# A change to a kernel

A Trainium2 kernel in Tile for eight cores. Each change is traced through the code before it is run; then its result is given, and at the end why.

## The inputs

From the reference program:

~~~python
D_MODEL = 1024
BATCH = 1
SEQ = 1024
DEPTH = 2
N_META = 16
CONV_WIDTH = 4
NORM_EPS = 1e-6
RG_WIDTH = 2 * D_MODEL
RG_BLOCK = 256
RG_BLOCKS = RG_WIDTH // RG_BLOCK
RG_C = 8.0
DN_HEAD_DIM = 128
DN_QK_HEADS = D_MODEL // DN_HEAD_DIM
DN_V_HEADS = 2 * DN_QK_HEADS
DN_QK_WIDTH = DN_QK_HEADS * DN_HEAD_DIM
DN_V_WIDTH = DN_V_HEADS * DN_HEAD_DIM
DN_CONV_CH = 2 * DN_QK_WIDTH + DN_V_WIDTH
DN_PROJ = DN_CONV_CH + DN_V_WIDTH + 4 * DN_V_HEADS
CHUNK = 64
N_A_LAYERS = (DEPTH + 1) // 2
N_B_LAYERS = DEPTH // 2
kernel_name = "hybrid_rglru_gdn_meta_encoder"
_drawn_inputs = setup_float32
def setup_float32(seed: int = 0) -> dict:
    key = jax.random.key(0)
    ks = jax.random.split(key, 16)
    nrm = jax.random.normal
    f32 = jnp.float32
    a0 = jax.random.uniform(ks[8], (N_A_LAYERS, 2, RG_WIDTH), f32, 0.9, 0.999)
    dt = jax.random.uniform(ks[13], (N_B_LAYERS, 2, DN_V_HEADS), f32, 0.001, 0.1)
    return {
        "x": nrm(ks[0], (BATCH, SEQ, D_MODEL), f32),
        "meta_tokens": nrm(ks[1], (N_META, D_MODEL), f32),
        "norm_w": 1.0 + 0.1 * nrm(ks[2], (DEPTH, 2, D_MODEL), f32),
        "rg_w_in": nrm(ks[3], (N_A_LAYERS, D_MODEL, 2 * RG_WIDTH), f32) * D_MODEL ** -0.5,
        "rg_conv_w": nrm(ks[4], (N_A_LAYERS, CONV_WIDTH, RG_WIDTH), f32) * CONV_WIDTH ** -0.5,
        "rg_conv_b": 0.01 * nrm(ks[5], (N_A_LAYERS, RG_WIDTH), f32),
        "rg_gate_w": nrm(ks[6], (N_A_LAYERS, 2, 2, RG_BLOCKS, RG_BLOCK, RG_BLOCK), f32) * RG_BLOCK ** -0.5,
        "rg_gate_b": 0.1 * nrm(ks[7], (N_A_LAYERS, 2, 2, RG_BLOCKS, RG_BLOCK), f32),
        "rg_lambda": jnp.log(a0) - jnp.log1p(-a0),
        "rg_w_out": nrm(ks[9], (N_A_LAYERS, RG_WIDTH, D_MODEL), f32) * RG_WIDTH ** -0.5,
        "dn_w_in": nrm(ks[10], (N_B_LAYERS, D_MODEL, DN_PROJ), f32) * D_MODEL ** -0.5,
        "dn_conv_w": nrm(ks[11], (N_B_LAYERS, CONV_WIDTH, DN_CONV_CH), f32) * CONV_WIDTH ** -0.5,
        "dn_a_log": jnp.log(jax.random.uniform(ks[12], (N_B_LAYERS, 2, DN_V_HEADS), f32, 1.0, 16.0)),
        "dn_dt_bias": jnp.log(jnp.expm1(dt)),
        "dn_norm_w": 1.0 + 0.1 * nrm(ks[14], (N_B_LAYERS, DN_HEAD_DIM), f32),
        "dn_w_out": nrm(ks[15], (N_B_LAYERS, DN_V_WIDTH, D_MODEL), f32) * DN_V_WIDTH ** -0.5,
    }
def setup_float32(seed=0):
    import zlib
    import numpy as np
    out = dict(_drawn_inputs(seed))
    spreads = {}
    factors = {}
    for name, (base, spread) in spreads.items():
        noise = np.random.default_rng([zlib.crc32(name.encode()), seed]).standard_normal(out[name].shape)
        drawn = base * np.exp(spread * noise) if base else spread * noise
        out[name] = __import__('jax').numpy.asarray(drawn.astype(out[name].dtype))
    for name, factor in factors.items():
        out[name] = (out[name] * factor).astype(out[name].dtype)
    return out
def setup_inputs():
    return {k: jnp.asarray(v).astype(jnp.bfloat16) for k, v in setup_float32(0).items()}
~~~

## The kernel

This version passes the check below. Parts that the changes do not touch are left out, as marked.

~~~python
from concourse import mybir, bass
from concourse.kernels.custom_comms.mesh import tile_mesh_allgather_device, tile_mesh_alltoall_device
BF = mybir.dt.bfloat16
F32 = mybir.dt.float32
A = mybir.AluOpType
AF = mybir.ActivationFunctionType
G8 = [list(range(8))]
R8 = ("core_a", "core_b", "hbm")
EPS = 1e-6
T = 1040
TOKCH = [(0, 400), (400, 384), (784, 256)]
def input_shard_spec():
# ... lines 13 to 21 left out
def bc(ap, n, axis):
    ap = ap.unsqueeze(axis)
    shape = list(ap.shape)
    shape[axis] = n
    return ap.broadcast_to(shape)
class Act:
# ... lines 28 to 32 left out
    def phase(self, name):
        f = self.s.preload_act_table_set(name)
        for i in self.seen + ([self.fence] if self.fence is not None else []):
            self.tc.add_manual_dep(f.ins, i.ins.name, self.info, reason="activation phase")
        self.seen, self.fence = [], f
    def activation(self, out, in_, func, **kw):
        i = self.s.activation(out, in_, func, **kw)
        if func in self.TABLED:
            if self.fence is not None:
                self.tc.add_manual_dep(i.ins, self.fence.ins.name, self.info, reason="activation phase")
            self.seen.append(i)
        return i
    def __getattr__(self, n):
        return getattr(self.s, n)
LNEXP, TANHEXP, SQRT, SILU = "natural_log_exp_and_others", "exp_and_others", "sqrt_and_others", "silu_and_others"
def kernel(tc, ins, outs):
    nc = tc.nc
    V, P, PE, SY = nc.vector, nc.gpsimd, nc.tensor, nc.sync
    S = Act(tc)
# ... lines 52 to 58 left out
    with es:
        cst = es.enter_context(tc.sbuf_pool(name="cst", bufs=1))
        def ctile(shape, dt, name):
            return cst.tile(shape, dt, name=name)
        kq = ctile([128, 2, T], BF, "kq")
        vv = ctile([128, 2, T], BF, "vv")
        zb = ctile([128, 2, 1024], BF, "zb")
        h1t = ctile([128, 1024], F32, "h1t")
        gg = ctile([128, 9, 4], BF, "gg")
        be = ctile([128, 9, 4], BF, "be")
# ... lines 69 to 76 left out
        wB = wtile([128, 8, 776], BF, "wB")
        wab = wtile([128, 8, 8], BF, "wab")
        dgB = wtile([128, 4, 4, 128], BF, "dgB")
        ag = [wtile([128, 8, 4, 130], BF, f"ag{i}") for i in range(2)]
# ... lines 81 to 90 left out
        gw = pa.tile([128, 2, 2, 2, 256], BF, name="gw")
# ... lines 92 to 97 left out
        xc = pa.tile([128, 2, T], BF, name="xc")
# ... lines 99 to 102 left out
        SY.dma_start(out=xm[:], in_=meta[:, :])
# ... lines 104 to 126 left out
        o_cw, o_cb, o_gb, o_lam, o_nw, o_dq, o_dk, o_dv, o_dn = off
        win = ins["rg_w_in"][0]
        SY.dma_start(out=w1[:, :, 0:256], in_=win[:, bass.ds(pid * 256, 256)].rearrange("(k p) n -> p k n", p=128))
        SY.dma_start(out=w1[:, :, 256:512], in_=win[:, bass.ds(pid * 256 + 2048, 256)].rearrange("(k p) n -> p k n", p=128))
        SY.dma_start(out=xin[1][:], in_=x[512:1024, :].rearrange("(t p) d -> p t d", p=128))
        SY.dma_start(out=gw[:], in_=ins["rg_gate_w"][0].rearrange("d g n (k p) m -> p (d g n k) m", p=128).rearrange("p (d g k) m -> p d g k m", d=2, g=2))
        SY.dma_start(out=xo[:], in_=x[bass.ds(pid * 128, 128), :])
        SY.dma_start(out=mo[:], in_=meta[bass.ds(pid * 2, 2), :])
# ... lines 135 to 137 left out
        for dst, src, n in ((0, pid * 128, 128), (128, pid * 128 + 1024, 128), (256, pid * 256 + 2048, 256), (512, pid * 256 + 4096, 256)):
            SY.dma_start(out=wB[:, :, dst:dst + n], in_=dwi[:, bass.ds(src, n)].rearrange("(k p) n -> p k n", p=128))
        for j in range(4):
            SY.dma_start(out=wab[:, :, 2 * j:2 * j + 2], in_=dwi[:, bass.ds(pid * 2 + 6144 + 16 * j, 2)].rearrange("(k p) n -> p k n", p=128), allow_slow_non_contiguous=True)
        albf = ctile([128, 8], BF, "albf")
        S.dma_start(out=albf[:, 0:4], in_=ins["dn_a_log"].rearrange("a d h -> a (d h)").broadcast_to([128, 4]))
        S.dma_start(out=albf[:, 4:8], in_=ins["dn_dt_bias"].rearrange("a d h -> a (d h)").broadcast_to([128, 4]))
        ones = ctile([128, 128], BF, "ones")
        P.memset(ones[:], 1.0)
        def sel(o, i, pat, base, cm, op=A.is_ge, fill=0.0):
            P.affine_select(out=o, in_=i, pattern=pat, compare_op=op, fill=fill, base=base, channel_multiplier=cm)
        ident = ctile([128, 128], BF, "ident")
        sel(ident[:], ones[:], [[-1, 128]], 0, 1, op=A.is_equal)
        identf = ctile([128, 128], F32, "identf")
        V.tensor_copy(identf[:], ident[:])
        epsb = ctile([128, 1], F32, "epsb")
        V.memset(epsb[:], EPS)
# ... lines 155 to 160 stand in the diff
        sel(msf[:], ones[:], [[-1, 128]], -1, 1)
        sel(msb[:], ones[:], [[1, 128]], -1, -1)
        sel(uif[:], ones[:], [[1, 128]], 0, -1)
        sel(uib[:], ones[:], [[-1, 128]], 0, 1)
        ngm = ctile([128, 4, 128], BF, "ngm")
        V.tensor_scalar(ngm[:, 0:2, :], bc(msf[:], 2, 1), -30000.0, None, A.mult)
        V.tensor_scalar(ngm[:, 2:4, :], bc(msb[:], 2, 1), -30000.0, None, A.mult)
        um = ctile([128, 2, 128], BF, "um")
# ... lines 169 to 175 stand in the diff
            sel(t[:], o3, [[-b, nb], [0, b]], 0, 1)
            sel(t[:], t[:], [[b, nb], [0, b]], b - 1, -1)
            bd[b] = t[:].rearrange("p n b -> p (n b)")
# ... lines 179 to 186 stand in the diff
        psA = esa.enter_context(tc.psum_pool(name="psA", bufs=1))
        psY = ExitStack()
        def mmA(name):
            return psA.tile([128, 512], F32, name=name, tag="mm", bufs=5)
        def col(i):
            return pc[:, i:i + 1]
        with tc.psum_pool(name="psT", bufs=1) as psT:
            def params():
                pT = psT.tile([128, 8, 128], BF, name="pT", tag="tp", bufs=3)
                PE.transpose(pT[:, 0, 0:71], prow[:], ident[0:71, 0:71])
                V.tensor_copy(pc[:], pT[:, 0, 0:71])
                for h in range(2):
                    for k in range(8):
                        V.tensor_scalar(w1[:, k, 256 * h:256 * h + 256], w1[:, k, 256 * h:256 * h + 256], col(o_nw + k), None, A.mult)
            sqx = px.tile([128, 8, 400], BF, name="sqx")
            groups = ((0, 1, 2, 3), (4, 5, 6), (7, 8))
            for gi, (g0, gn) in enumerate(TOKCH):
                for t in groups[gi]:
                    if t == 0:
                        src, n, t0 = xm[:], 16, 0
                    else:
                        src, n, t0 = xin[(t - 1) // 4][:, (t - 1) % 4, :], 128, 16 + 128 * (t - 1)
# ... lines 209 to 218 left out
                pp = mmA("pp")
# ... lines 220 to 233 left out
        with tc.sbuf_pool(name="sA", bufs=1, reuse_waits="tile") as sA, tc.sbuf_pool(name="wkA", bufs=2, reuse_waits="tile") as wkA:
# ... lines 235 to 238 left out
            hgb = sA.tile([128, 8], F32, name="hgb")
# ... lines 240 to 248 left out
            csh = sA.tile([128, 4], F32, name="csh")
            cs1 = sA.tile([128, 4], F32, name="cs1")
# ... lines 251 to 253 left out
            P.memset(xb[:, :, T + 1:T + 3], 0.0)
            def proj(m, evac):
                for (t0, n) in TOKCH:
                    pp = mmA("pp")
                    for k in range(8):
                        PE.matmul(pp[:, 0:n], lhsT=w1[:, k, 128 * m:128 * m + 128], rhs=xT[:, k, t0:t0 + n], start=(k == 0), stop=(k == 7))
                    evac(pp, t0, n)
            for c in range(2):
                proj(c, lambda pp, t0, n: V.tensor_tensor(xb[:, c, 1 + t0:1 + t0 + n], pp[:, 0:n], rsx[:, t0:t0 + n], A.mult))
            for k in range(8):
                V.tensor_scalar(wB[:, k, 0:768], wB[:, k, 0:768], col(o_nw + 16 + k), None, A.mult)
            V.tensor_tensor(wab[:], wab[:], bc(pc[:, o_nw + 16:o_nw + 24], 8, 2), A.mult)
            S.phase(TANHEXP)
            for c in range(2):
                for (t0, n) in TOKCH:
# ... lines 269 to 313 stand in the diff
                    h = wkA.tile([128, T], BF, name=f"h{d}")
                    if d == 0:
                        V.tensor_tensor_scan(h[:], av[:], ti[:], 0.0, A.mult, A.add)
# ... lines 317 to 332 stand in the diff
            def pyv(m):
                return py[:, m // 3, (m % 3) * 130:(m % 3) * 130 + 130]
            for c in range(2):
                for m in range(8):
                    for r in range(8):
                        PE.matmul(pyv(m), lhsT=wo1[:, r, c, 128 * m:128 * m + 128], rhs=ot[c][:, r, :], start=(c == 0 and r == 0 and m % 3 == 0), stop=(c == 1 and r == 7), skip_group_check=True)
            w1q = sM.tile([128, 8], F32, name="w1q")
            V.tensor_scalar(w1q[:], pc[:, o_nw + 8:o_nw + 16], 0.25, None, A.mult)
            grp = [(0, 3), (3, 3), (6, 2)]
            sqy = sM.tile([128, 8, 130], BF, name="sqy")
            yw = sM.tile([128, 8, 130], BF, name="yw")
            for b, (m0, nm) in enumerate(grp):
                src = py[:, b, 0:130 * nm].rearrange("p (m t) -> p m t", t=130)
                S.activation(sqy[:, m0:m0 + nm, :], src, AF.Square, scale=0.25)
# ... lines 347 to 379 left out
        psD = psD_.enter_context(tc.psum_pool(name="psD", bufs=1, reuse_waits="tile"))
        sD = psD_.enter_context(tc.sbuf_pool(name="sD", bufs=1, reuse_waits="tile"))
        esW = ExitStack()
        sB = esW.enter_context(tc.sbuf_pool(name="sB", bufs=1, reuse_waits="tile"))
        wD = esW.enter_context(tc.sbuf_pool(name="wD", bufs=2, reuse_waits="tile"))
        St = {}
        R = {}
        ready = set()
        done = set()
        def ps(name):
            return psD.tile([128, 4, 128], F32, name=name, tag="ps", bufs=6)
        def psl(name):
            return psD.tile([128, 512], F32, name=name, tag="ps", bufs=6)
        def pst(name):
            return psD.tile([128, 4, 128], BF, name=name, tag="pt", bufs=2)
        def w(name, tag, bufs):
            return wD.tile([128, 4, 128], BF, name=name, tag=tag, bufs=bufs)
        cp = sB.tile([128, 4, T + 3], BF, name="cp")
        P.memset(cp[:, :, 0:1], 0.0)
        P.memset(cp[:, :, T + 1:T + 3], 0.0)
        agm = sB.tile([128, 8, 8, 2], BF, name="agm")
        for q in range(2):
            V.tensor_copy(agm[:, 4 * q:4 * q + 4].rearrange("p k r t -> p r k t"), ag[q][:, :, :, 0:2])
        agm = agm[:].rearrange("p k r t -> p k (r t)")
        def agk(k, r0, r1):
            return ag[k // 4][:, r0:r1, k % 4, 2:130]
        SEG = ((None, 0, 16), (0, 16, 512), (4, 528, 512))
        wcol = (128, 0, 256, 384, 512, 640)
        def bproj(c, si):
            r, t0, n = SEG[si]
            pp = psl("pp")
            for k in range(8):
# ... lines 412 to 434 stand in the diff
        V.tensor_copy(ab[0:16, 0, :], pab[0:16, 0, :])
        sp = sB.tile([128, 4, 9, 4], F32, name="spB")
        V.tensor_tensor(sp[:, 0], ab[:, :, 0:4], bc(albf[:, 4:8], 9, 1), A.add)
        V.tensor_scalar(sp[:, 1], sp[:, 0], -1.0, None, A.mult)
        V.tensor_tensor(sp[:, 1], sp[:, 1], sp[:, 0], A.min)
        S.activation(sp[:, 1], sp[:, 1], AF.Exp)
        S.activation(sp[:, 1], sp[:, 1], AF.Ln, bias=one1[:])
        V.tensor_scalar(sp[:, 0], sp[:, 0], 0.0, None, A.max)
        V.tensor_tensor(sp[:, 0], sp[:, 0], sp[:, 1], A.add)
        ea = sB.tile([128, 4], F32, name="ea")
        S.activation(ea[:], albf[:, 0:4], AF.Exp)
        V.tensor_scalar(ea[:], ea[:], -1.0, None, A.mult)
        V.tensor_tensor(gg[:], sp[:, 0], bc(ea[:], 9, 1), A.mult)
        P.affine_select(out=gg[:, 0, :], in_=gg[:, 0, :], pattern=[[0, 4]], compare_op=A.is_ge, fill=0.0, base=15, channel_multiplier=-1)
        S.activation(sp[:, 2], ab[:, :, 4:8], AF.Exp, scale=-1.0)
        V.tensor_scalar(sp[:, 2], sp[:, 2], 1.0, None, A.add)
        V.reciprocal(sp[:, 3], sp[:, 2])
        V.tensor_copy(be[:], sp[:, 3])
        pg = psl("pg")[:, 0:180].rearrange("p (i e) -> p i e", e=36)
        ggf = gg[:].rearrange("p c d -> p (c d)")
        for i, m in enumerate((uif, uib, msf, msb, ones)):
            PE.matmul(pg[:, i, :], lhsT=m[:], rhs=ggf, start=True, stop=True)
        pgv = pg.rearrange("p i (c d) -> p i c d", d=4)
        sc = sB.tile([128, 2, 9, 4], F32, name="sc")
        for d in range(2):
            S.activation(sc[:, 0, :, 2 * d:2 * d + 2], pgv[:, d, :, 2 * d:2 * d + 2], AF.Exp)
            S.activation(sc[:, 1, :, 2 * d:2 * d + 2], pgv[:, 2 + d, :, 2 * d:2 * d + 2], AF.Exp)
# ... lines 462 to 467 stand in the diff
                sqk = sB.tile([128, 400], BF, name="sqk", bufs=2)
                rk = sB.tile([128, 400], BF, name="rk", bufs=2)
                ln = sB.tile([128, 400], F32, name="ln", bufs=2)
# ... lines 471 to 531 stand in the diff
            if c > 0:
                pe = ps("pe")
                PE.matmul(pe[:], lhsT=ones[:], rhs=rg[:], start=True, stop=True)
                qd = sD.tile([128, 4, 128], BF, name=f"qd{c}")
# ... lines 536 to 559 stand in the diff
            P.tensor_tensor(r["kt"][0:C, 0:nd, :], bc(r["tokk"][0:C, :], nd, 1), dhb(kts, C, c, nd), A.mult)
        def qside(c):
            C, tk, ndir, nd = geom(c)
            r = R[c]
            pk = ps("pk")
            PE.matmul(pk[:, 0, :], lhsT=kq[:, 0, tk], rhs=kq[:, 1, tk], start=True, stop=True)
            kqs = wD.tile([128, 128], BF, name="kqs", bufs=2)
            S.copy(kqs[:], pk[:, 0, :])
            V.tensor_tensor(r["QK"][:], r["QK"][:], bc(kqs[:], 4, 1), A.mult)
            V.tensor_tensor(r["qd"][:], r["qd"][:], bc(kq[:, 1, tk], 4, 1), A.mult)
        def vtok(c):
            C, tk, ndir, nd = geom(c)
            pt = pst("pt")
            for i in range(2):
                PE.transpose(pt[0:C, i, :], vv[:, i, tk], ident[:])
            if c == 0:
                tokv = sD.tile([128, 2, 128], BF, name="tokv0")[:]
            else:
                tokv = vv[:, :, tk]
            S.copy(tokv[0:C], pt[0:C, 0:2])
            R.setdefault(c, {})["tokv"] = tokv
        def vzproj():
            for c in range(1, 6):
                for si in range(3):
                    if c >= 4 and si == 0:
                        continue
                    bproj(c, si)
                    yield
                if c < 4:
# ... lines 589 to 615 stand in the diff
                return (dh // 2) * 8 + 2 * ci + dh % 2
            def expT():
                for ci, c in enumerate(full):
                    ue = w("ue", "ue", 2)
                    for d in range(2):
                        V.tensor_tensor(ue[:, 2 * d:2 * d + 2].rearrange("p u (n b) -> p u n b", b=b), bc(U[:, ux(ci, 2 * d):ux(ci, 2 * d) + 2, :], 128 // b, 2), bc(bd[b].rearrange("p (n b) -> p n b", b=b), 2, 1), A.mult)
                    pt = pst("pt")
                    for dh in range(4):
                        PE.transpose(pt[:, dh, :], ue[:, dh, :], ident[:])
                    ut = w("ut", "ut", 8)
                    S.copy(ut[:], pt[:])
# ... lines 627 to 635 stand in the diff
                    def v3(t):
                        return t[:, 0:npc * 4 * b].rearrange("p (u e) -> p u e", e=b)
                    py_ = psl("py_")
                    pyv_ = v3(py_)
                    for ci in range(c0, c0 + npc):
                        for dh in range(4):
                            PE.matmul(pyv_[:, yx(ci, dh), :], lhsT=R[full[ci]]["PO"][lv][:, dh, :], rhs=U[:, ux(ci, dh), :], start=True, stop=True)
                    Y = wD.tile([128, 256], BF, name="Y", tag="Y", bufs=4)
                    Yv = v3(Y)
                    S.copy(Yv, pyv_)
                    yield
                    pz = psl("pz")
                    pzv = v3(pz)
                    for ci in range(c0, c0 + npc):
                        for dh in range(4):
                            PE.matmul(pzv[:, yx(ci, dh), :], lhsT=UT[full[ci]][:, dh, :], rhs=Yv[:, yx(ci, dh), :], start=True, stop=True)
                    for d in range(2):
                        uu = slice(ux(c0, 2 * d), ux(c0, 2 * d) + 2 * npc)
                        yy = slice(2 * npc * d, 2 * npc * d + 2 * npc)
                        zo, uo = (slice(0, b), slice(b, 2 * b)) if d == 0 else (slice(b, 2 * b), slice(0, b))
                        V.scalar_tensor_tensor(Un[:, uu, zo], U[:, uu, :], hmk[:, lv, d:d + 1], pzv[:, yy, :], A.mult, A.add)
                        V.tensor_scalar(Un[:, uu, uo], U[:, uu, :], hmk[:, lv, 1 - d:2 - d], None, A.mult)
                    yield
                U = Un
                b *= 2
                yield from expT()
            for ci, c in enumerate(full):
# ... lines 663 to 669 stand in the diff
                    V.tensor_tensor(y[:, 2 * d:2 * d + 2, hf], p_[:, 2 * d:2 * d + 2, 0:64], bc(ident[:, hf], 2, 1), A.add)
                ke = w("ke", "ke", 2)
                V.tensor_tensor(ke[:], bc(r["tokk"][:], 4, 1), dhb(kes, 128, c, 4), A.mult)
                yield
                pX = ps("px")
                for dh in range(4):
                    PE.matmul(pX[:, dh, :], lhsT=y[:, dh, :], rhs=UT[c][:, dh, :], start=True, stop=True)
                X = sD.tile([128, 4, 128], BF, name=f"X{c}")
                S.copy(X[:], pX[:])
                r["X"] = X
                yield
                pw = ps("pw")
                for dh in range(4):
                    PE.matmul(pw[:, dh, :], lhsT=ke[:, dh, :], rhs=X[:, dh, :], start=True, stop=True)
# ... lines 684 to 689 left out
        def chain(d):
            order = list(range(0, 9)) if d == 0 else list(range(8, 0, -1))
            Sc = None
            for c in order:
# ... lines 694 to 696 left out
                C = r["C"]
                r["S%d" % d] = Sc
                pv = ps("pv")
                for h in range(2):
                    dh = 2 * d + h
# ... lines 702 to 723 left out
        def outp():
            for c in (4, 5, 3, 6, 2, 7, 1, 8):
# ... lines 726 to 729 left out
                for h in range(2):
                    ops = []
                    for d in range(2):
                        dh = 2 * d + h
# ... lines 734 to 741 left out
                of = sD.tile([128, 2, 128], BF, name="of", bufs=3)
                V.tensor_tensor(of[:], po[:, 0:2, :], zb[:, :, tt], A.mult)
                yield
                pn = ps("pn")
                PE.matmul(pn[:, 0:2, :], lhsT=ones[:], rhs=s[:], start=True, stop=True)
                ro = sD.tile([128, 2, 128], F32, name="ro", bufs=3)
                S.activation(ro[:], pn[:, 0:2, :], AF.Ln, scale=1.0 / 128, bias=epsb[:])
                rb = sD.tile([128, 2, 128], BF, name="rb", bufs=3)
                S.activation(rb[:], ro[:], AF.Exp, scale=-0.5)
                V.tensor_tensor(oT[:, :, tt], of[:], rb[:], A.mult)
                yield
        oT = kq[:, :, 16:T]
        GA, GB = [0, 1, 8, 2, 7], [3, 6, 4, 5]
        def run(gens, until=None):
            gens = list(gens)
            while gens and not (until is not None and until not in gens):
                for g in list(gens):
# ... lines 759 to 765 stand in the diff
                yield from g
        def after(n, g):
            for _ in range(n):
                yield
            yield from g
        def vstage():
            yield from vzproj()
            for c in GA + GB:
# ... lines 774 to 793 stand in the diff
        wo2 = pb.tile([128, 8, 2, 1024], BF, name="wo2")
        for i in range(4):
            SY.dma_start(out=wo2[:, 2 * i:2 * i + 2], in_=ins["dn_w_out"][0][512 * i:512 * i + 512, :].rearrange("(r c p) n -> p r c n", p=128, c=2))
        run(rest + [outp()])
        with tc.sbuf_pool(name="sF", bufs=1, reuse_waits="tile") as sF:
            psF = psD
            nw3 = sF.tile([128, 1024], BF, name="nw3")
            SY.dma_start(out=nw3[:], in_=ins["norm_w"][1, 1:2, :].broadcast_to([128, 1024]))
            ofl = []
            for h in range(2):
                o = sF.tile([128, 8, 128], BF, name=f"ofl{h}")
                tile_mesh_alltoall_device(tc, o[:], oT[:, h].rearrange("p (r t) -> p r t", t=128), replica_groups=G8)
                ofl.append(o)
            pf_ = [psl("pf0"), psl("pf1")]
            for q in range(2):
                for i in range(16):
                    h, r = i // 8, i % 8
                    PE.matmul(pf_[q][:], lhsT=ofl[h][:, r, :], rhs=wo2[:, r, h, 512 * q:512 * q + 512], start=(i == 0), stop=(i == 15))
            ss = sF.tile([128, 4], F32, name="ss")
            jk = sF.tile([128, 2, 512], BF, name="jk")
            for q in range(2):
                S.activation(jk[:, q], pf_[q][:], AF.Square, accum_out=ss[:, q:q + 1])
# ... lines 816 to 829 stand in the diff
~~~

## The check

Each version is built for the chip and then run in the instruction-level simulator with its race detector on. The run must end, and the outputs must be finite and agree with the reference within bounds. A version can fail by a data race, a semaphore race, a deadlock, NaN or inf, wrong values, a read of memory that it has not written, or a refusal by the build. The simulator fills memory that was never written with NaN and refuses most reads of bytes that still belong to an earlier tile. Tile gives a tile its slot at its first write; tiles of one tag take their slots in the order in which the code first writes them, while other ready work may be reordered; a deadlock over slots is found when the kernel is built.

## Change 1, to the kernel above

~~~diff
--- before.py
+++ after.py
@@ -155,6 +155,8 @@
         qsb = ctile([128, 1], F32, "qsb")
         import math
         V.memset(qsb[:], math.log(128.0 ** -0.5))
+        hsb = ctile([128, 1], F32, "hsb")
+        V.memset(hsb[:], math.log(0.5))
         one1 = ctile([128, 1], F32, "one1")
         V.memset(one1[:], 1.0)
         msf, msb, uif, uib = (ctile([128, 128], BF, n) for n in ("msf", "msb", "uif", "uib"))
@@ -169,7 +171,7 @@
         V.tensor_copy(um[:, 0], uif[:])
         V.tensor_copy(um[:, 1], uib[:])
         bd = {}
-        for b in (16, 32, 64):
+        for b in (8, 16, 32, 64):
             nb = 128 // b
             t = ctile([128, nb, b], BF, f"bd{b}")
             o3 = ones[:].rearrange("p (n b) -> p n b", b=b)
@@ -179,8 +181,12 @@
         mo32 = ctile([128, 128], BF, "mo32")
         mo64 = ctile([128, 128], BF, "mo64")
         mo128 = ctile([128, 128], BF, "mo128")
-        bd16n = ctile([128, 128], BF, "bd16n")
-        V.tensor_tensor(bd16n[:], ident[:], bd[16], A.subtract)
+        bd8n = ctile([128, 128], BF, "bd8n")
+        V.tensor_tensor(bd8n[:], ident[:], bd[8], A.subtract)
+        bd16n = ctile([16, 16], BF, "bd16n")
+        V.tensor_tensor(bd16n[:], ident[0:16, 0:16], bd[16][0:16, 0:16], A.subtract)
+        mo16 = ctile([128, 128], BF, "mo16")
+        V.tensor_tensor(mo16[:], bd[8], bd[16], A.subtract)
         V.tensor_tensor(mo32[:], bd[16], bd[32], A.subtract)
         V.tensor_tensor(mo64[:], bd[32], bd[64], A.subtract)
         V.tensor_tensor(mo128[:], bd[64], ones[:], A.subtract)
@@ -269,45 +275,46 @@
                     pp = mmA("pp")
                     for k in range(4):
                         PE.matmul(pp[:, 0:n], lhsT=dgA[:, c, k, :], rhs=xb[:, c, t0 + k:t0 + k + n], start=(k == 0), stop=(k == 3))
-                    S.activation(xc[:, c, t0:t0 + n], pp[:, 0:n], AF.Identity, bias=col(o_cb + c))
+                    if c == 0:
+                        S.activation(xc[:, c, t0:t0 + n], pp[:, 0:n], AF.Identity, bias=col(o_cb + c))
+                    else:
+                        V.tensor_scalar(xc[:, c, t0:t0 + n], pp[:, 0:n], col(o_cb + c), None, A.add)
             def zev(c):
                 def f(pp, t0, n):
                     V.tensor_tensor(zs[:, c, t0:t0 + n], pp[:, 0:n], rsx[:, t0:t0 + n], A.mult)
                 return f
-            for c in range(2):
-                pend = []
-                for d in range(2):
-                    tr = wkA.tile([128, T], F32, name="tr", tag="f32", bufs=5)
-                    ti = wkA.tile([128, T], BF, name="ti", bufs=3)
-                    for g, dst in ((0, tr), (1, ti)):
-                        for (t0, n) in TOKCH:
-                            pp = mmA("pp")
-                            for k in range(2):
-                                PE.matmul(pp[:, 0:n], lhsT=gw[:, d, g, k, 128 * c:128 * c + 128], rhs=xc[:, k, t0:t0 + n], start=(k == 0), stop=(k == 1))
-                            i = (d * 2 + g) * 2 + c
-                            S.activation(dst[:, t0:t0 + n], pp[:, 0:n], AF.Tanh, scale=0.5, bias=hgb[:, i:i + 1])
-                        if g == 0:
-                            av = wkA.tile([128, T], F32, name="av", tag="f32", bufs=5)
-                            a2 = wkA.tile([128, T], F32, name="a2", tag="f32", bufs=5)
-                            j = d * 2 + c
-                            S.activation(av[:], tr[:], AF.Exp, scale=csh[:, j:j + 1], bias=csh[:, j:j + 1])
-                            if c == 1 and d == 1:
-                                S.activation(a2[:], tr[:], AF.Exp, scale=cs1[:, j:j + 1], bias=cs1[:, j:j + 1])
-                            else:
-                                P.tensor_tensor(a2[:], av[:], av[:], A.mult)
-                            P.tensor_scalar(a2[:], a2[:], 1.0, -1.0, A.min, A.mult)
-                    V.tensor_scalar(ti[:], ti[:], 1.0, None, A.add)
-                    V.tensor_tensor(ti[:], ti[:], xc[:, c, :], A.mult)
-                    pend.append((av, a2, ti))
+            pend = {}
+            def gates(c, d):
+                tr = wkA.tile([128, T], F32, name="tr", tag="f32", bufs=6)
+                ti = wkA.tile([128, T], BF, name="ti", bufs=4)
+                for g, dst in ((0, tr), (1, ti)):
+                    for (t0, n) in TOKCH:
+                        pp = mmA("pp")
+                        for k in range(2):
+                            PE.matmul(pp[:, 0:n], lhsT=gw[:, d, g, k, 128 * c:128 * c + 128], rhs=xc[:, k, t0:t0 + n], start=(k == 0), stop=(k == 1))
+                        i = (d * 2 + g) * 2 + c
+                        S.activation(dst[:, t0:t0 + n], pp[:, 0:n], AF.Tanh, scale=0.5, bias=hgb[:, i:i + 1])
+                    if g == 0:
+                        av = wkA.tile([128, T], F32, name="av", tag="f32", bufs=6)
+                        a2 = wkA.tile([128, T], F32, name="a2", tag="f32", bufs=6)
+                        j = d * 2 + c
+                        S.activation(av[:], tr[:], AF.Exp, scale=csh[:, j:j + 1], bias=csh[:, j:j + 1])
+                        E = V if c == 1 and d == 1 else P
+                        E.tensor_tensor(a2[:], av[:], av[:], A.mult)
+                        E.tensor_scalar(a2[:], a2[:], 1.0, -1.0, A.min, A.mult)
+                V.tensor_scalar(ti[:], ti[:], 1.0, None, A.add)
+                V.tensor_tensor(ti[:], ti[:], xc[:, c, :], A.mult)
+                pend[c, d] = (av, a2, ti)
+            def zgate(c):
                 proj(2 + c, zev(c))
                 tz = wkA.tile([128, T], BF, name="tz", bufs=1)
                 S.activation(tz[:], zs[:, c], AF.Tanh, scale=0.5)
                 V.tensor_scalar(tz[:], tz[:], 1.0, None, A.add)
                 V.tensor_tensor(zs[:, c], tz[:], zs[:, c], A.mult)
-                S.phase(SQRT)
+            def scans(c):
                 hh = []
                 for d in range(2):
-                    av, a2, ti = pend[d]
+                    av, a2, ti = pend[c, d]
                     sq = wkA.tile([128, T], BF, name="sq")
                     S.activation(sq[:], a2[:], AF.Sqrt, bias=one1[:])
                     V.tensor_tensor(ti[:], ti[:], sq[:], A.mult)
@@ -317,16 +324,27 @@
                     else:
                         V.tensor_tensor_scan(h[:, ::-1], av[:, ::-1], ti[:, ::-1], 0.0, A.mult, A.add)
                     hh.append(h)
-                S.phase(TANHEXP if c == 0 else LNEXP)
-                for k in range(4):
-                    for cc in range(2):
-                        ci = (o_dk + k, o_dq + k, o_dv + 2 * k, o_dv + 2 * k + 1)[2 * c + cc]
-                        P.tensor_scalar(dgB[:, 2 * c + cc, k, :], ident[:], col(ci), None, A.mult)
                 hs = wkA.tile([128, T], BF, name="hs", bufs=1)
                 V.tensor_tensor(hs[:], hh[0][:], hh[1][:], A.add)
                 V.tensor_tensor(oA[c][:, :, 0:2], hs[:, 0:16].rearrange("p (r t) -> p r t", t=2), zs[:, c, 0:16].rearrange("p (r t) -> p r t", t=2), A.mult)
                 V.tensor_tensor(oA[c][:, :, 2:130], hs[:, 16:].rearrange("p (r t) -> p r t", t=128), zs[:, c, 16:].rearrange("p (r t) -> p r t", t=128), A.mult)
                 tile_mesh_alltoall_device(tc, ot[c][:], oA[c][:], replica_groups=G8)
+            gates(0, 0)
+            gates(0, 1)
+            zgate(0)
+            gates(1, 0)
+            S.phase(SQRT)
+            scans(0)
+            S.phase(TANHEXP)
+            gates(1, 1)
+            zgate(1)
+            S.phase(SQRT)
+            scans(1)
+            S.phase(LNEXP)
+            for c in range(4):
+                for k in range(4):
+                    ci = (o_dk + k, o_dq + k, o_dv + 2 * k, o_dv + 2 * k + 1)[c]
+                    P.tensor_scalar(dgB[:, c, k, :], ident[:], col(ci), None, A.mult)
         with tc.sbuf_pool(name="sM", bufs=1) as sM:
             h1 = sM.tile([128, 8, 130], F32, name="h1")
             py = psM.tile([128, 3, 512], F32, name="py")
@@ -412,23 +430,39 @@
                 rhs = agm[:, k, :] if r is None else agk(k, r, r + 4)
                 PE.matmul(pp[:, 0:n], lhsT=wB[:, k, wcol[c]:wcol[c] + 128], rhs=rhs, start=(k == 0), stop=(k == 7))
             if c >= 4:
-                S.activation(zb[:, c - 4, t0 - 16:t0 - 16 + n], pp[:, 0:n], AF.Silu)
-            elif c % 2:
+                S.copy(zb[:, c - 4, t0 - 16:t0 - 16 + n], pp[:, 0:n])
+            elif c >= 2:
+                V.tensor_copy(cp[:, c, 1 + t0:1 + t0 + n], pp[:, 0:n])
+            else:
                 S.copy(cp[:, c, 1 + t0:1 + t0 + n], pp[:, 0:n])
-            else:
-                V.tensor_copy(cp[:, c, 1 + t0:1 + t0 + n], pp[:, 0:n])
         def bconv(c, t0, n):
             dst = (kq[:, 0], kq[:, 1], vv[:, 0], vv[:, 1])[c]
             pp = psl("pp")
             for k in range(4):
                 PE.matmul(pp[:, 0:n], lhsT=dgB[:, c, k, :], rhs=cp[:, c, t0 + k:t0 + k + n], start=(k == 0), stop=(k == 3))
-            S.activation(dst[:, t0:t0 + n], pp[:, 0:n], AF.Silu)
+            if c == 0:
+                tk_ = sB.tile([128, 400], BF, name="rk", bufs=2)
+                S.activation(tk_[:, 0:n], pp[:, 0:n], AF.Tanh, scale=0.5)
+                V.scalar_tensor_tensor(dst[:, t0:t0 + n], tk_[:, 0:n], 1.0, pp[:, 0:n], A.add, A.mult)
+            else:
+                S.copy(dst[:, t0:t0 + n], pp[:, 0:n])
+        kpp = [psl(f"kpp{si}") for si in range(3)]
+        def kproj(q):
+            for si in range(3):
+                r, t0, n = SEG[si]
+                for k in range(4 * q, 4 * q + 4):
+                    rhs = agm[:, k, :] if r is None else agk(k, r, r + 4)
+                    PE.matmul(kpp[si][:, 0:n], lhsT=wB[:, k, 128:256], rhs=rhs, start=(k == 0), stop=(k == 7))
+                if q == 1:
+                    S.copy(cp[:, 0, 1 + t0:1 + t0 + n], kpp[si][:, 0:n])
         pab = psl("pab")[:, 0:72].rearrange("p (t e) -> p t e", e=8)
-        for t in range(9):
-            n = 16 if t == 0 else 128
-            for k in range(8):
-                lhs = agm[:, k, :] if t == 0 else ag[k // 4][:, t - 1, k % 4, 2:130]
-                PE.matmul(pab[0:n, t, :], lhsT=lhs, rhs=wab[:, k, :], start=(k == 0), stop=(k == 7))
+        for q in range(2):
+            for t in (1, 2, 3, 4, 5, 6, 7, 8, 0):
+                n = 16 if t == 0 else 128
+                for k in range(4 * q, 4 * q + 4):
+                    lhs = agm[:, k, :] if t == 0 else ag[q][:, t - 1, k % 4, 2:130]
+                    PE.matmul(pab[0:n, t, :], lhsT=lhs, rhs=wab[:, k, :], start=(t == 1 and k == 0), stop=(k == 7), skip_group_check=True)
+            kproj(q)
         ab = sB.tile([128, 9, 8], F32, name="ab")
         V.memset(ab[:, 0, :], 0.0)
         V.tensor_copy(ab[:, 1:9, :], pab[:, 1:9, :])
@@ -462,6 +496,25 @@
         S.activation(gt[:], pgv[:, 4], AF.Exp)
         V.tensor_scalar(kes[:], sc[:, 0], -1.0, None, A.mult)
         V.tensor_tensor(kts[:], sc[:, 1], be[:], A.mult)
+        ic8 = sD.tile([128, 8], BF, name="ic8")
+        V.tensor_reduce(ic8[:], ident[:].rearrange("p (n b) -> p b n", b=8), mybir.AxisListType.X, A.max)
+        ic16 = sD.tile([128, 16], BF, name="ic16")
+        V.tensor_reduce(ic16[:], ident[:].rearrange("p (n b) -> p b n", b=16), mybir.AxisListType.X, A.max)
+        hmk = sD.tile([128, 3, 2], F32, name="hmk")
+        for lv, b in ((0, 16), (1, 32), (2, 64)):
+            V.tensor_reduce(hmk[:, lv, 0:1], bd[b // 2].rearrange("p (n b) -> p n b", b=b)[:, :, 0:b // 2], mybir.AxisListType.XY, A.max)
+            V.tensor_scalar(hmk[:, lv, 1:2], hmk[:, lv, 0:1], -1.0, 1.0, A.mult, A.add)
+        Yx = [sD.tile([128, 4, 128], BF, name=f"Yx{i}") for i in range(4)]
+        for y in Yx:
+            P.tensor_copy(y[:], bc(ident[:], 4, 1))
+        Pz = sD.tile([16, 2, 16], BF, name="Pz")
+        P.memset(Pz[:], 0.0)
+        def geom(c):
+            if c == 0:
+                return 16, slice(0, 16), 1, 2
+            return 128, slice(16 + 128 * (c - 1), 16 + 128 * c), 2, 4
+        def dhb(t, C, c, nd):
+            return bc(t[0:C, c, 0:nd], 128, 2)
         def l2norm(i):
             for (t0, n) in TOKCH:
                 tt = slice(t0, t0 + n)
@@ -471,61 +524,26 @@
                 V.tensor_tensor(sqk[:, 0:n], kq[:, i, tt], kq[:, i, tt], A.mult)
                 pp = psl("pp")
                 PE.matmul(pp[:, 0:n], lhsT=ones[:], rhs=sqk[:, 0:n], start=True, stop=True)
-                S.activation(ln[:, 0:n], pp[:, 0:n], AF.Ln, bias=epsb[:])
+                S.activation(ln[:, 0:n], pp[:, 0:n], AF.Ln, bias=epsb[:], scale=0.25 if i == 0 else 1.0)
                 if i == 0:
-                    S.activation(rk[:, 0:n], ln[:, 0:n], AF.Exp, scale=-0.5)
+                    S.activation(rk[:, 0:n], ln[:, 0:n], AF.Exp, scale=-0.5, bias=hsb[:])
                 else:
                     S.activation(rk[:, 0:n], ln[:, 0:n], AF.Exp, scale=-0.5, bias=qsb[:])
                 V.tensor_tensor(kq[:, i, tt], kq[:, i, tt], rk[:, 0:n], A.mult)
                 yield
-        S.phase(SILU)
-        for si in range(3):
-            bproj(0, si)
-        for (t0, n) in TOKCH:
-            bconv(0, t0, n)
-        S.phase(LNEXP)
-        for _ in l2norm(0):
-            pass
-        ic16 = sD.tile([128, 16], BF, name="ic16")
-        V.tensor_reduce(ic16[:], ident[:].rearrange("p (n b) -> p b n", b=16), mybir.AxisListType.X, A.max)
-        hmk = sD.tile([128, 2, 2], F32, name="hmk")
-        for lv, b in ((0, 32), (1, 64)):
-            V.tensor_reduce(hmk[:, lv, 0:1], bd[b // 2].rearrange("p (n b) -> p n b", b=b)[:, :, 0:b // 2], mybir.AxisListType.XY, A.max)
-            V.tensor_scalar(hmk[:, lv, 1:2], hmk[:, lv, 0:1], -1.0, 1.0, A.mult, A.add)
-        Yx = [sD.tile([128, 4, 128], BF, name=f"Yx{i}") for i in range(4)]
-        for y in Yx:
-            P.tensor_copy(y[:], bc(ident[:], 4, 1))
-        Pz = sD.tile([128, 2, 128], BF, name="Pz")
-        P.memset(Pz[:], 0.0)
-        def geom(c):
-            if c == 0:
-                return 16, slice(0, 16), 1, 2
-            return 128, slice(16 + 128 * (c - 1), 16 + 128 * c), 2, 4
-        def dhb(t, C, c, nd):
-            return bc(t[0:C, c, 0:nd], 128, 2)
-        def front(c):
+        def decay(c):
             C, tk, ndir, nd = geom(c)
             r = R.setdefault(c, {})
             r["C"] = C
-            pt = pst("pt")
-            PE.transpose(pt[0:C, 0, :], kq[:, 0, tk], ident[:])
-            tokk = wD.tile([128, 128], BF, name="tokk", bufs=9)
-            S.copy(tokk[0:C], pt[0:C, 0])
-            r["tokk"] = tokk
             rg = w("rg", "rg", 2)
             for d in range(ndir):
                 s2 = slice(2 * d, 2 * d + 2)
                 V.tensor_tensor(rg[0:C, s2, 0:C], bc(um[0:C, d, 0:C], 2, 1), bc(gg[0:C, c, s2], C, 2), A.mult)
-            pk = ps("pk")
-            PE.matmul(pk[0:C, 0, 0:C], lhsT=kq[:, 0, tk], rhs=kq[:, 0, tk], start=True, stop=True)
-            kk = wD.tile([128, 128], BF, name="kk", bufs=3)
-            S.copy(kk[0:C, 0:C], pk[0:C, 0, 0:C])
             pd = ps("pd")
             for d in range(ndir):
                 s2 = slice(2 * d, 2 * d + 2)
                 PE.matmul(pd[0:C, s2, 0:C], lhsT=(msf, msb)[d][0:C, 0:C], rhs=rg[0:C, s2, 0:C], start=True, stop=False)
                 PE.matmul(pd[0:C, s2, 0:C], lhsT=ident[0:C, 0:C], rhs=ngm[0:C, s2, 0:C], start=False, stop=True)
-            yield
             Dt = sD.tile([128, 4, 128], BF, name=f"QK{c}")
             r["QK"] = Dt
             S.activation(Dt[0:C, 0:nd, 0:C], pd[0:C, 0:nd, 0:C], AF.Exp)
@@ -536,24 +554,38 @@
                 S.activation(qd[:], pe[:], AF.Exp)
                 r["qd"] = qd
             V.tensor_tensor(Dt[0:C, 0:nd, 0:C], Dt[0:C, 0:nd, 0:C], bc(be[0:C, c, 0:nd], C, 2), A.mult)
-            yield
+        def front(c):
+            C, tk, ndir, nd = geom(c)
+            r = R[c]
+            Dt = r["QK"]
+            pk = ps("pk")
+            PE.matmul(pk[0:C, 0, 0:C], lhsT=kq[:, 0, tk], rhs=kq[:, 0, tk], start=True, stop=True)
+            kk = wD.tile([128, 128], BF, name="kk", bufs=3)
+            S.copy(kk[0:C, 0:C], pk[0:C, 0, 0:C])
             Pm = w("Pm", "Pm", 6)
+            r["Pm"] = Pm
             V.tensor_tensor(Pm[0:C, 0:nd, 0:C], bc(kk[0:C, 0:C], nd, 1), Dt[0:C, 0:nd, 0:C], A.mult)
             if c == 0:
                 r["Pd"] = Pz
-                V.tensor_tensor(Pz[0:C, 0:nd, 0:C], Pm[0:C, 0:nd, 0:C], bc(bd16n[0:C, 0:C], nd, 1), A.mult)
+                V.tensor_tensor(Pz[0:C, 0:nd, 0:C], Pm[0:C, 0:nd, 0:C], bc(bd16n[:], nd, 1), A.mult)
             else:
-                Pd = w("Pd", "Pd", 8)
-                V.tensor_tensor(Pd[:], Pm[:], bc(bd16n[:], 4, 1), A.mult)
+                Pd = w("Pd", "PO", 32)
+                V.tensor_tensor(Pd[:], Pm[:], bc(bd8n[:], 4, 1), A.mult)
                 r["Pd"] = Pd
-                r["PO"] = []
-                for lv, m in enumerate((mo32, mo64, mo128)):
-                    PO = w("PO", "PO", 24)
-                    P.tensor_tensor(PO[:], Pm[:], bc(m[:], 4, 1), A.mult)
-                    r["PO"].append(PO)
+            pt = pst("pt")
+            PE.transpose(pt[0:C, 0, :], kq[:, 0, tk], ident[:])
+            tokk = wD.tile([128, 128], BF, name="tokk", bufs=9)
+            S.copy(tokk[0:C], pt[0:C, 0])
+            r["tokk"] = tokk
             kt = sD.tile([128, 4, 128], BF, name=f"kt{c}")
             r["kt"] = kt
-            yield
+            r["PO"] = []
+        def offdiag(c):
+            r = R[c]
+            for m in (mo16, mo32, mo64, mo128):
+                PO = w("PO", "PO", 32)
+                P.tensor_tensor(PO[:], r["Pm"][:], bc(m[:], 4, 1), A.mult)
+                r["PO"].append(PO)
         def ktail(c):
             C, tk, ndir, nd = geom(c)
             r = R[c]
@@ -589,27 +621,44 @@
                     for (t0, n) in TOKCH:
                         bconv(c, t0, n)
                         yield
-            V.tensor_tensor(zb[:], zb[:], bc(col(o_dn), 2, 1).broadcast_to([128, 2, 1024]), A.mult)
-        def prep(cs):
-            full = [c for c in cs if c > 0]
-            units = [(c, 2 * d + h) for d in range(2) for c in full for h in range(2)] + ([(0, 0), (0, 1)] if 0 in cs else [])
-            nu = len(units)
+            S.phase(SILU)
+            S.activation(kq[:, 1], kq[:, 1], AF.Silu)
+            for h in range(2):
+                S.activation(vv[:, h], vv[:, h], AF.Silu)
+            for h in range(2):
+                S.activation(zb[:, h], zb[:, h], AF.Silu)
+                V.tensor_scalar(zb[:, h], zb[:, h], col(o_dn), None, A.mult)
+            S.phase(LNEXP)
+            yield
+        def prep0():
             uc = None
             for it in range(15):
                 pu = psD.tile([128, 32, 16], F32, name="pu", tag="ps", bufs=6)
+                for dh in range(2):
+                    PE.matmul(pu[0:16, dh, :], lhsT=Pz[0:16, dh, 0:16], rhs=ic16[0:16, :] if uc is None else uc[:, dh, :], start=True, stop=True)
+                uc = wD.tile([16, 2, 16], BF, name="uc0", bufs=2)
+                V.tensor_tensor(uc[:], pu[0:16, 0:2, :], bc(ic16[0:16, :], 2, 1), A.add)
+                yield
+            pt = pst("pt")
+            for h in range(2):
+                PE.transpose(pt[0:16, h, 0:16], uc[:, h, :], ident[0:16, 0:16])
+            X0 = sD.tile([128, 2, 16], BF, name="X0")
+            S.copy(X0[0:16], pt[0:16, 0:2, 0:16])
+            R[0]["X"] = X0
+            ready.add(0)
+        def prep(cs):
+            full = [c for c in cs if c > 0]
+            units = [(c, 2 * d + h) for d in range(2) for c in full for h in range(2)]
+            nu = len(units)
+            uc = None
+            for it in range(7):
+                pu = psD.tile([128, 64, 8], F32, name="pu", tag="ps", bufs=6)
                 for u, (c, dh) in enumerate(units):
-                    PE.matmul(pu[:, u, :], lhsT=R[c]["Pd"][:, dh, :], rhs=ic16[:] if uc is None else uc[:, u, :], start=True, stop=True)
-                uc = wD.tile([128, 18, 16], BF, name="uc", tag="uc", bufs=5)
-                V.tensor_tensor(uc[:, 0:nu, :], pu[:, 0:nu, :], bc(ic16[:], nu, 1), A.add)
-                yield
-            if 0 in cs:
-                pt = pst("pt")
-                for h in range(2):
-                    PE.transpose(pt[0:16, h, 0:16], uc[0:16, nu - 2 + h, :], ident[0:16, 0:16])
-                X0 = sD.tile([128, 2, 16], BF, name="X0")
-                S.copy(X0[0:16], pt[0:16, 0:2, 0:16])
-                R[0]["X"] = X0
-            b = 16
+                    PE.matmul(pu[:, u, :], lhsT=R[c]["Pd"][:, dh, :], rhs=ic8[:] if uc is None else uc[:, u, :], start=True, stop=True)
+                uc = wD.tile([128, 16, 8], BF, name="uc", tag="uc", bufs=5)
+                V.tensor_tensor(uc[:], pu[:, 0:nu, :], bc(ic8[:], nu, 1), A.add)
+                yield
+            b = 8
             U = uc
             UT = {}
             def ux(ci, dh):
@@ -627,9 +676,9 @@
                     UT[c] = ut
                     yield
             yield from expT()
-            for lv in range(2):
+            for lv in range(3):
                 Un = wD.tile([128, 16, 2 * b], BF, name=f"un{lv}", bufs=2)
-                npc = 4 if lv == 0 else 2
+                npc = 4 if lv < 2 else 2
                 for c0 in range(0, len(full), npc):
                     def yx(ci, dh):
                         return (dh // 2) * 2 * npc + 2 * (ci - c0) + dh % 2
@@ -663,7 +712,7 @@
                 r = R[c]
                 p_ = ps("py3")
                 for dh in range(4):
-                    PE.matmul(p_[:, dh, 0:64], lhsT=r["PO"][2][:, dh, :], rhs=U[:, ux(ci, dh), :], start=True, stop=True)
+                    PE.matmul(p_[:, dh, 0:64], lhsT=r["PO"][3][:, dh, :], rhs=U[:, ux(ci, dh), :], start=True, stop=True)
                 y = Yx[2 * (0 not in cs) + ci % 2]
                 for d in range(2):
                     hf = slice(64 * d, 64 * d + 64)
@@ -759,7 +808,7 @@
                     try:
                         next(g)
                     except StopIteration:
-                        gens.remove(g)
+                        gens = [x for x in gens if x is not g]
             return gens
         def seq(*gs):
             for g in gs:
@@ -774,20 +823,30 @@
                 vtok(c)
                 yield
             ktail(0)
-            ready.add(0)
         def qstage():
             yield from l2norm(1)
             for c in (4, 5, 3, 6, 2, 7, 1, 8):
                 qside(c)
                 yield
-        for c in GA + GB:
-            for _ in front(c):
-                pass
-        S.phase(SILU)
+        S.phase(TANHEXP)
+        for (t0, n) in TOKCH:
+            bconv(0, t0, n)
+        for c in GA:
+            decay(c)
+        S.phase(LNEXP)
+        for _ in l2norm(0):
+            pass
+        for c in GA:
+            front(c)
+        for c in GB:
+            decay(c)
+        for c in GB:
+            front(c)
+        for c in GA[1:] + GB:
+            offdiag(c)
         vs = vstage()
         pA, pB = prep(GA), prep(GB)
-        rest = run([pA, pB, vs], until=vs)
-        S.phase(LNEXP)
+        rest = run([pA, pA, pB, vs, prep0()], until=vs)
         rest = run(rest + [chain(0), chain(1), qstage()], until=pB)
         esW.close()
         pb = psD_.enter_context(tc.sbuf_pool(name="pb", bufs=1, reuse_waits="tile"))
@@ -816,14 +875,14 @@
             V.tensor_tensor(ss[:, 2:3], ss[:, 0:1], ss[:, 1:2], A.add)
             S.activation(ss[:, 2:3], ss[:, 2:3], AF.Ln, scale=1.0 / 1024, bias=epsb[:])
             S.activation(ss[:, 3:4], ss[:, 2:3], AF.Exp, scale=-0.5)
-            fo = sF.tile([128, 1024], BF, name="fo")
-            ft = sF.tile([128, 1024], F32, name="ft")
+            ft = sF.tile([128, 2, 512], F32, name="ft")
             for q in range(2):
                 c = slice(512 * q, 512 * q + 512)
-                V.scalar_tensor_tensor(ft[:, c], pf_[q][:], ss[:, 3:4], nw3[:, c], A.mult, A.mult)
-                V.tensor_tensor(fo[:, c], ft[:, c], h1t[:, c], A.add)
-            fa = sF.tile([128, 8, 1024], BF, name="fa")
-            tile_mesh_allgather_device(tc, fa[:], fo[:], "R p f -> S p R f", replica_groups=G8)
-            SY.dma_start(out=out[0].rearrange("(r p) d -> p r d", p=128), in_=fa[:])
+                fo = sF.tile([128, 512], BF, name=f"fo{q}")
+                V.scalar_tensor_tensor(ft[:, q], pf_[q][:], ss[:, 3:4], nw3[:, c], A.mult, A.mult)
+                V.tensor_tensor(fo[:], ft[:, q], h1t[:, c], A.add)
+                fa = sF.tile([128, 8, 512], BF, name=f"fa{q}")
+                tile_mesh_allgather_device(tc, fa[:], fo[:], "R p f -> S p R f", replica_groups=G8)
+                SY.dma_start(out=out[0].rearrange("(r p) d -> p r d", p=128)[:, :, c], in_=fa[:])
         psD_.close()
         esw.close()
~~~

### Trace

1. Inventory, in diff order.
- Constants: `hsb`, `bd[8]`, `bd8n`, a [16,16] `bd16n` and `mo16`.
- Phase A: the conv evacuation is split over S and V. `gates`, `zgate` and `scans` replace the loop, with tag `f32` 5 to 6 and `ti` 3 to 4. The `dgB` writes move after `scans(1)`.
- Projection: `bproj` and `bconv` evacuations change. `kpp` takes three `ps` banks, and `pab` accumulates in two passes.
- Solver: `ic8`, three-level `hmk`, and `Pz` [16,2,16]. `front` splits into `decay`, `front` and `offdiag`. `Pd` moves to tag `PO` with 32 slots.
- vzproj: late Silu. `prep0` is separate and `prep` starts at b = 8.
- `run` filters its list, and `pA` is listed twice.
- Output: two halves `fo0/fo1` and `fa0/fa1`.

2. Constants. `bd8n = ident - bd[8]` reads tiles written just above it. With b = 8, nb is 16, so `t` is [128,16,8] and flattens to 128. `bd16n[:]` has 16 partitions and pairs with `ident[0:16,0:16]`. `mo16 = bd[8] - bd[16]` is the negated off-diagonal part of 16-blocks, the same sign as `mo32`. These close.

3. Does the `f32` tag fit in six slots in phase A? The order is tr00, av00, a200, tr01, av01, a201, tr10, av10, a210, tr11, av11, a211. tr10 takes tr00's slot and av10 takes tr01's. For a210, the holders are av00, a200, av01, a201, tr10 and av10. tr10's last reader is the Exp that writes `av`, since the c=1,d=1 branch no longer reads `tr` for `a2`, so its slot frees. tr11 waits for `scans(0)`, which is earlier in the code. `ti` needs 00, 01, 10 and then 11 after `scans(0)` frees one; four slots suffice. The SQRT and TANHEXP fences follow the same code order, so no cycle arises.

4. Does `pab` accumulate correctly when only `t == 1 and k == 0` has `start`? That matmul writes 128 partitions, so it clears the bank's written-bits in all four quadrants. In q=0, t=2..8 and t=0 find clear bits and overwrite, then add. In q=1 every matmul adds. t=0 covers 16 partitions and comes last. The Trainium skill's PSUM page describes this idiom: `first_mm` only on the first matmul issued in that bank × quadrant, and disjoint columns. `kpp[0..2]` are separate banks, so 4 of 6 `ps` slots are in use. `stop` falls at k=7. Sound.

5. Scaling of k. `bconv(0)` gives `(tanh(x/2)+1)*x = 2*silu(x)`. `l2norm(0)` takes Ln of 0.25 times the sum, plus eps, and Exp with bias log 0.5 gives 0.5/norm. The product is k/norm. The scalar_tensor_tensor has one PSUM tensor input, which is legal. The temporary uses name `rk`, shape [128,400], bufs 2, matching `l2norm`.

6. Next, the tags of `front` and `offdiag`. The lines are:
- `Pm = w("Pm", "Pm", 6)` followed by `r["Pm"] = Pm`
- `Pd = w("Pd", "PO", 32)`
- `PO = w("PO", "PO", 32)` with `P.tensor_tensor(PO[:], r["Pm"][:], ...)` in `offdiag`.

The code order is `front` over GA = 0,1,8,2,7, then `front` over GB = 3,6,4,5, and only then `offdiag` over 1,8,2,7,3,6,4,5. Each `Pm` of a full chunk is therefore read by its `offdiag`, which stands after all nine fronts. Before the change, the PO products were made inside the same `front`.

7. `Pm` slots by hand.
- First writes 1 to 6 are Pm0, Pm1, Pm8, Pm2, Pm7 and Pm3. All six slots are taken.
- Pm0 is read only by the `Pz` product on V, and chunk 0 has no `offdiag`. It releases, and Pm6 takes its slot.
- Pm4 is the eighth. The holders are Pm1, Pm8, Pm2, Pm7, Pm3 and Pm6, each still awaiting four reads from its `offdiag`.

Can the scheduler pull `offdiag(1)` ahead of `front(4)`, since its inputs are ready? Its reads are also first writes of tag `PO`.

8. `PO` order by hand. The tag's first writes in code order are Pd1, Pd8, Pd2, Pd7, Pd3, Pd6, Pd4, Pd5, then PO(1,mo16) and so on. Tiles of one tag are first written in code order, so PO(1,mo16) cannot precede Pd4 and Pd5. Pd4 is written by `V.tensor_tensor(Pd[:], Pm[:], ...)`, which reads Pm4. The loop is:
- Pm4 needs a slot from Pm1, or another of the six.
- Any such release needs that chunk's `offdiag`.
- Every `offdiag` write stands behind Pd4 in tag `PO`.
- Pd4 needs Pm4.

Nothing breaks this. Free `PO` slots (6 of 32 used) do not help, because the order binds, not space. Had `Pd` kept its own tag, `offdiag(1)` could have been pulled forward; with the shared tag it cannot.

9. Would the 40 tiles in 32 `PO` slots stall on their own? The first 24 PO tiles fit beside 8 `Pd`. The last 8 can take the slots of the `Pd` tiles, which the seven trips of `prep` release without reading any `PO`. That alone closes; step 8 does not depend on it.

10. Solver shapes. `nu` is 16, so `pu[:, 0:16, :]` is 8 wide and matches `uc` [128,16,8]. The Y widths are 4·4·8=128, 4·4·16=256 and 2·4·32=256, all within 256. `Un` reaches width 64, and `["PO"][3]` is `mo128`. Seven trips after the seed suffice for nilpotent 8-blocks. `prep0` keeps 15 for its 16-block.

11. Generators. In `run([pA, pA, pB, ...])` the exhausted `pA` may be called again from the snapshot. It raises StopIteration again and the filter is harmless. `prep0` has fewer trips than `vs`, so `ready` holds 0 before `chain(0)` is added. The Silu block stands in one step between two phases, so no Exp is traced inside it.

12. Output halves. Each `fo`/`fa` pair has its own name, and the two DMAs write disjoint columns `c`. Gather internals are not printed. Phase A grows SBUF by about 6 KiB per partition, and the total cannot be formed from the printed lines.

13. Weighing. The arithmetic, written-bits and shapes hold. The `Pm`/`PO` slot cycle follows from printed lines on every schedule and arises while the kernel is built, before any simulation. The only rival is a space refusal, which nothing printed shows. The forecast is a deadlock over slots, found at build.

Verdict before the run: it deadlocks (chance of passing: 4 in 100).

### Result

The version deadlocked.

~~~text
concourse.bass_interp.DeadlockException: Deadlock detected!
Tile ke_2543 (needed by I-2544, InstTensorTensor from kernel.py::721) is waiting for a slot of tag 'ke' (without tag= or offset=, a tile's tag is its name) of pool 'wD' (bufs=2); all of that tag's slots are held by ke_2432, ke_2493.
Tile Pm_1480 (needed by I-1481, InstTensorTensor from kernel.py::567) is waiting for a slot of tag 'Pm' (without tag= or offset=, a tile's tag is its name) of pool 'wD' (bufs=6); all of that tag's slots are held by Pm_1342, Pm_1355, Pm_1368, Pm_1381, Pm_1454, Pm_1467.
If the tiles on a line above must be live at the same time, raise bufs= for their tag or give some of them another tag.
Core 0, ins I-1483, InstTensorTensor from kernel.py::573 deadlocked waiting for instruction I-1481, InstTensorTensor from kernel.py::567 to complete in instruction I-1483
Core 0, ins I-1494, InstTensorTensor from kernel.py::567 deadlocked waiting for instruction I-1481, InstTensorTensor from kernel.py::567 to start in instruction I-1494
Core 0, ins I-1496, InstTensorTensor from kernel.py::573 deadlocked waiting for instruction I-1494, InstTensorTensor from kernel.py::567 to complete in instruction I-1496
Core 0, ins I-1496, InstTensorTensor from kernel.py::573 deadlocked waiting for instruction I-1483, InstTensorTensor from kernel.py::573 to start in instruction I-1496
Core 0, ins I-1503, InstTensorTensor from kernel.py::587 deadlocked waiting for instruction I-1496, InstTensorTensor from kernel.py::573 to start in instruction I-1503
Core 0, ins I-1505, InstTensorTensor from kernel.py::587 deadlocked waiting for instruction I-1503, InstTensorTensor from kernel.py::587 to start in instruction I-1505
Core 0, ins I-1507, InstTensorTensor from kernel.py::587 deadlocked waiting for instruction I-1505, InstTensorTensor from kernel.py::587 to start in instruction I-1507
Core 0, ins I-1513, InstTensorTensor from kernels/tile_
~~~

## Trying a fix

Step 8 found this loop. `Pm_1480` is Pm4, sixth-slot refusal of tag `Pm`; I-1503 at line 587 waits for I-1496, Pd5, in tag `PO`. `ke_2543` is downstream. Running `offdiag` over `GA[1:]` before `front` over `GB` frees `Pm` slots without extra space.

~~~diff
--- before.py
+++ after.py
@@ -841,7 +841,9 @@
         for c in GB:
             decay(c)
+        for c in GA[1:]:
+            offdiag(c)
         for c in GB:
             front(c)
-        for c in GA[1:] + GB:
+        for c in GB:
             offdiag(c)
         vs = vstage()
~~~

The `PO` order becomes four `Pd`, sixteen products, four `Pd`, sixteen products. Pm4 and Pm5 can then take slots released by the first products. The first 32 writes fit; the last eight need eight freed slots, and the eight `Pd` tiles, which both `prep` generators release in their seven trips without those products, can give them. No byte is added. The remaining risk is a numerical or ordering fault hidden until now, since the build never finished. Chance of passing: 82 in 100.

The patched version passed the check.

The run confirms that moving GA's products ahead of GB's `front` clears the build and the check; the patched version was not run on a chip. It cures the cycle and gives up only the placing of `offdiag` for GA after all nine fronts. The cause's "sixth-slot refusal" is wrong: Pm4 is the eighth `Pm` tile, asking for one of six held slots. The check asked for no further edit.

## Why change 1 failed

The deciding rule, given in the check's description, is that tiles of one tag are first written in the order of the code. Free slots in `PO` cannot override it. Before the change, each chunk's products were made inside its own `front`, so its `Pm` could be released before later chunks needed one. `Pd` also had a tag of its own, apart from `PO`.

On a chip. The build stops while the instructions are being ordered, so no program exists and nothing reaches a chip.

The trace in hindsight. The forecast was right. Steps 6 to 8 decided it, and "6 of 32 used" recounts correctly.

Step 3 has two false reasons, neither changing its close. "then 11 after `scans(0)` frees one": four `ti` tiles fit four slots, so none must be freed. "since the c=1,d=1 branch no longer reads `tr`" is given for tr10, which belongs to c=1, d=0 and never had that read.

Step 9 recounts correctly: 32 products plus 8 `Pd` make 40 tiles for 32 slots. The patched version has the same total and passes, though its `Pd` tiles and products are first written in another order; change 1's own order was never run past the cycle.

Step 8's remark on a separate `Pd` tag was not run. Step 12 left the gather internals and the space total open; the patched version shows no fault there.

To carry over. When a loop body is split so that a tile's last reader moves into a later loop, count the tiles held between the loops against that tag's `bufs`. If they exceed it, check whether the releasing reader must wait for the blocked write, for example through its inputs, through a fence such as those of `S.phase`, or through a tag that it writes and whose earlier tiles, in code order, depend on that write.
